# A change to a kernel

A Trainium2 kernel in raw Bass. Each change is traced through the code before it is run; then its result is given, and at the end why.

## The inputs

From the reference program:

~~~python
D_MODEL = 2048
BATCH = 1
SEQ = 256
DEPTH = 1
HEAD_DIM = 64
Q_BLOCK = 128
A_GROUPS = ((128, 1), (512, 4), (2048, 16))
A_HEADS_PER_GROUP = 4
A_HEADS = A_HEADS_PER_GROUP * len(A_GROUPS)
B_HEADS = 8
B_KV_HEADS = 2
B_WINDOW = 128
C_HEADS = 12
C_KV_HEADS = 2
CMP_BLOCK = 32
CMP_STRIDE = 16
CMP_HIDDEN = 256
SLC_BLOCK = 64
SLC_TOPK = 16
C_WINDOW = 512
N_BRANCHES = 3
D_FF = 5632
RMS_EPS = 1e-6
NEG_INF = -1e30
A_OUT = A_HEADS_PER_GROUP * HEAD_DIM
B_OUT = B_HEADS * HEAD_DIM
C_OUT = C_HEADS * HEAD_DIM
A_QKV_COLS = 3 * A_HEADS * HEAD_DIM
B_Q_COLS = B_HEADS * HEAD_DIM
B_KV_COLS = 2 * B_KV_HEADS * HEAD_DIM
C_Q_COLS = C_HEADS * HEAD_DIM
C_KV_COLS = 6 * C_KV_HEADS * HEAD_DIM
C_GATE_COLS = 3 * C_HEADS
GATE_COLS = N_BRANCHES * D_MODEL
IN_COLS = A_QKV_COLS + B_Q_COLS + B_KV_COLS + C_Q_COLS + C_KV_COLS + C_GATE_COLS + GATE_COLS
DEPTH_2 = 2
GRID_W = 64
D_MIX = D_MODEL
N_MIXERS = 4
D_GROUP = D_MIX // N_MIXERS
N_NA_HEADS = D_GROUP // HEAD_DIM
def setup_inputs(seed=0):
    out = dict(first_inputs(seed))
    for name, value in second_inputs(seed + 1).items():
        if name != "x":
            out[name + "_2"] = value
    return out
def setup_inputs(seed=0):
    import zlib
    import numpy as np
    out = dict(_drawn_inputs(seed))
    spreads = {}
    factors = {'qk_gain': 3.149,
     'sinks': 8.0,
     'cmp_pos': 8.0,
     'ffn2_norm': 2.83,
     'norm_g_2': 8.0,
     'b_ada_2': 7.006,
     'na_rel_bias_2': 8.0,
     'conv_b_2': 8.0,
     'conv_ln_g_2': 8.0,
     'conv_ln_b_2': 8.0,
     'final_g_2': 5.523}
    for name, (base, spread) in spreads.items():
        noise = np.random.default_rng([zlib.crc32(name.encode()), seed]).standard_normal(out[name].shape)
        drawn = base * np.exp(spread * noise) if base else spread * noise
        out[name] = __import__('jax').numpy.asarray(drawn.astype(out[name].dtype))
    for name, factor in factors.items():
        out[name] = (out[name] * factor).astype(out[name].dtype)
    return out
~~~

## The kernel

This version passes the check below. Parts that the changes do not touch are left out, as marked.

~~~python
from contextlib import ExitStack
from math import prod
import numpy as np
import concourse.bass as bass
from concourse import mybir
F32 = mybir.dt.float32
F32R = mybir.dt.float32r
ALU = mybir.AluOpType
ACT = mybir.ActivationFunctionType
AXX = mybir.AxisListType.X
P = 128
S = 256
# ... lines 13 to 113 left out
    def tiles(keep, dist=d):
# ... lines 115 to 118 left out
                                tiles(d >= 0)], axis=1))
    dc = t[:, None] - (CMP_STRIDE * np.arange(NCMP) + CMP_END)[None, :]
    put("cdist", np.concatenate([np.where(dc >= 0, dc, NEG)[:P], np.where(dc >= 0, dc, NEG)[P:]], 1))
    put("cmask", np.concatenate([(dc >= 0)[:P], (dc >= 0)[P:]], 1).astype(float))
    half = DH // 2
    inv = np.float32(10000.0) ** (-np.arange(half, dtype=np.float32) / np.float32(half))
    ang = (t.astype(np.float32)[:, None] * inv[None, :]).astype(np.float64)
    put("cos", np.cos(ang).T[p % half])
    put("sin", np.sin(ang).T[p % half] * np.where(p % DH < half, -1.0, 1.0)[:, None])
    dts = (t[None, :] - t[:, None]).astype(float)
    put("dpos", np.concatenate([np.maximum(dts, 0)[:P], np.maximum(dts, 0)[P:]], 1))
    put("dneg", np.concatenate([np.maximum(-dts, 0)[:P], np.maximum(-dts, 0)[P:]], 1))
    a = 2 * np.pi * np.outer(p, p) / P
    put("dft", np.concatenate([np.cos(a), np.sin(a)], 1))
    a = 2 * np.pi * (np.outer(t, t) % S) / S
    n = 1 / np.sqrt(S * P)
    put("dcos", np.concatenate([n * np.cos(a)[:P, :HALF], n * np.cos(a)[P:, :HALF]], 1))
    put("dsin", np.concatenate([-n * np.sin(a)[:P, :HALF], -n * np.sin(a)[P:, :HALF]], 1))
    col = p % DH
    start = np.clip(col - 8, 0, DH - 16)
    kc = np.arange(DH)
    put("wmask", np.where((kc[None] >= start[:, None]) & (kc[None] < start[:, None] + 16), 0.0, -1e30))
    return c
PARAM_TILES = [
    [("ffn1_norm", 16)],
    [("mix_norm", 16), ("ffn2_norm", 16), ("cmp_pos", 32), ("qk_gain", 6), ("norm_g_2", 32)],
    [("b_ada_2", 96), ("c_2", 16)],
    [("conv_w_2a", 124)], [("conv_w_2b", 124)],
    [("conv_b_2", 8), ("conv_ln_g_2", 8), ("conv_ln_b_2", 8)],
]
PCOL, _at = {}, 0
for _tile in PARAM_TILES:
    for _name, _w in _tile:
        PCOL[_name] = _at
        _at += _w
PARAMS = _at
SCR = 2 * SLAB
AT = 2 * SLAB
SILU = AT + 2 * FC * S
ADA_RING = SILU + 2 * WN
ADA_ACC = ADA_RING + 2 * SLAB
QK, VN, OSP = 0, 25 * S, 48
GT = VN + TT * 9 * P
SQ, LN, RS, VRAW = GT, GT + 1024, GT + 2048, GT + 3072
CRAW, CBLK, CHID = GT + 4096, GT + 4608, GT + 5568
CTMP = CHID + 4 * 2 * NCMP
CRAWH = CTMP + S
W2C = GT + 8192
SQ_SPLIT = GT + 9216
OT = GT + 48 * S
EB = OT + 4 * S
EW, PW = (6 * P, 12 * P), (6 * P, 12 * P)
PT = EB + sum(EW)
DIST = PT + sum(PW)
LQ, LV = 0, 16 * S
FX = LV + 2 * TT * 4 * P
LG = FX + 4 * S
CT = LG + 16 * S
UPAD = CT + 8 * S
UW = S + TAPS - 1
CY = UPAD + 4 * UW
NB = CY + 4 * S
LSQ = NB + 48 * DH
LT1, LT2 = LSQ + 1024, LSQ + 2048
LEB = LT2 + 1024
LPT = LEB + 2048
TAP0, TAPN = 5, 8
GATED = NB
RUN = 5 * 31 + DH
ODD = LT2 + 768
LATE_AT = SILU
UN = max(DIST + MIX_END - BASE_END, ADA_ACC + 2 * WN)
LNX = LPT
YRS = LPT + 512
TAIL = 3
FINAL_PARTS = ((0, 0, 1024), (0, 1024, 2048), (1, 0, 512), (1, 512, 1024), (1, 1024, 1536), (1, 1536, 2048))
LGT = 8192
MSP = GT + 16 * S
GATE_B, FINAL_B, DIAG, RES = 0, 8192, CT, CY
assert YRS + S <= LATE_AT and FINAL_B + D <= CT and DIAG + 2 * WN <= UPAD
# ... lines 199 to 204 stand in the diff
RAW_END = RAW_GROUPS * DC // KC
MASKED = RAW_END + 4
TURN_AT, ROUND_AT, REST_AT = 13, (18, 27, 28), (23, 30, 31)
assert RAW + 2 * DC * XW <= UPAD and RAW + (2 * DC - 4) * XW <= DIAG
class Signal:
    def __init__(self, handle, marks, final):
        self.handle, self.marks, self.final, self.n = handle, marks, final, 0
    def mark(self, *key):
        key = key[0] if len(key) == 1 else key
        self.n += 1
        self.marks[key] = self.n
        return self.handle, 1
    def after(self, *key):
        key = key[0] if len(key) == 1 else key
        return self.handle, self.marks[key] if self.final else 1
def build(nc, a, out, const, marks, final):
    ctx = ExitStack()
    with ctx:
        def sb(name, shape):
            return ctx.enter_context(nc.sbuf_tensor(name, shape, F32))
        def sbr(name, shape):
            return ctx.enter_context(nc.sbuf_tensor(name, shape, F32R))
        def sem(name):
            return ctx.enter_context(nc.semaphore(name))
        def signal(name):
            return Signal(sem(name), marks.setdefault(name, {}), final)
        x = sb("x_res", [P, TT, D])
        hx_at = nc.sbuf_base
        hx = sbr("h_split", [P, 2, DC, S])
        kcs = sb("kcs", [P, 3, NCMP])
        stage = sb("stage", [P, RING, SLAB])
        base = sb("base_consts", [P, BASE_END])
        par = sb("params", [P, PARAMS])
        mod = sb("mod", [P, 2, 48])
        ascale = sb("ascale", [P, 2, DC])
        ssq = sb("ssq", [P, 2, TT, 4])
        meansq = sb("meansq", [P, 2, TT])
        root = sb("root", [P, 2, TT])
        newton = sb("newton", [P, 3, TT])
        rstd = sb("rstd", [P, 6, TT])
        half_rstd = sb("half_rstd", [P, TT])
        rstd_b = sb("rstd_b", [P, S])
        cact = sb("cact", [P, DC])
        sinks = sb("sinks_b", [P, 8])
        logit = sb("logit_b", [P, 4, 8])
        negmax = sb("negmax", [P, 2, 6])
        den = sb("den", [P, 2, 6])
        rden = sb("rden", [P, 2, 6])
        gn = sb("gn", [P, TT, 36])
        kc = sb("kc", [P, NCMP])
        vc = sb("vc", [P, 2, DH])
        arena_pad = (-(-hx_at // 32) * 32 - -(-nc.sbuf_base // 32) * 32) % 256 // 4
        arena = sb("arena", [P, arena_pad + SHIFT + 3 * 2 * SLAB + UN])
        arena_at = nc.sbuf_base - (SHIFT + 3 * 2 * SLAB + UN) * 4
        h_plain = nc.alloc_sbuf_tensor_at("h_plain", [P, 2, DC, S], F32, offset=hx_at)
        def over(name, shape, dtype, at):
            return nc.alloc_sbuf_tensor_at(name, shape, dtype, offset=arena_at + 4 * at)
        ws = over("split_slabs", [P, SPLIT_FFN, 2, SLAB], F32R, 0)
        narrow_ws = over("narrow_split_slabs", [P, SPLIT_MIX, 2, SLAB], F32R, SHIFT)
        u_at = SHIFT + 3 * 2 * SLAB
        U = over("U", [P, UN], F32, u_at)
        ats = over("act_split", [P, 2, FC * S], F32R, u_at + AT - SHIFT)
        blocks_r = sbr("blocks_split", [P, P])
        squares_split = over("squares_split", [P, 2, 2, 2 * S], F32R, u_at + SQ_SPLIT)
        raw_views = [(nc.alloc_sbuf_tensor_at("raw_split_0", [P, DC * S + DC * XW], F32R, offset=hx_at),
                      nc.alloc_sbuf_tensor_at("raw_plain_0", [P, DC * S + DC * XW], F32, offset=hx_at), DC * S),
                     (over("raw_split_1", [P, 2 * DC * XW], F32R, u_at + RAW), over("raw_plain_1", [P, 2 * DC * XW], F32, u_at + RAW), DC * XW)]
        raw_last = over("raw_split_last", [P, XW], F32R, u_at + SILU)
        shift_out = sb("shift_out", [P, 2])
        norm_split = over("norm_split", [P, 2, 2, 2 * S], F32R, u_at + LEB)
        osp = over("heads_split", [P, 12, 2, S], F32R, u_at + OSP)
        msp = over("merged_split", [P, 2, DC, S], F32R, u_at + MSP)
        ps = ctx.enter_context(nc.psum_tensor("ps", [P, 8, 512], F32))
        def u(start, *shape):
            v = U[0:shape[0], start:start + prod(shape[1:])]
            if len(shape) == 3:
                v = v.rearrange("p (a b) -> p a b", a=shape[1])
            if len(shape) == 4:
                v = v.rearrange("p (a b c) -> p a b c", a=shape[1], b=shape[2])
            return v
# ... lines 285 to 303 left out
        lq, lv = u(LQ, P, 16, S), u(LV, P, 2 * TT, 4, P)
# ... lines 305 to 434 left out
        for n, parts in enumerate(slabs):
# ... lines 436 to 446 left out
        nth, nth_pool, nth_vec, slot, before, _user, _k = {}, {}, {}, {}, {}, {}, 0
# ... lines 448 to 501 left out
        def segment(bank, col, ecol, n, q, k, half, T, dist, slope):
            return dict(bank=bank, col=col, ecol=ecol, n=n, half=half, dist=dist, slope=slope,
# ... lines 504 to 506 left out
        def units_mix():
# ... lines 508 to 548 left out
            for i, un in enumerate(units):
# ... lines 550 to 557 left out
        def rows_of(j):
            return slice(j * DH, j * DH + DH)
# ... lines 560 to 566 left out
        partners = {10 + k: u(at, P, 2, S) for k, at in enumerate((LSQ, LSQ + 512, LEB + 512, LEB + 1536))}
# ... lines 568 to 581 left out
        for k, name in enumerate(("conv_b_2", "conv_ln_g_2", "conv_ln_b_2")):
# ... lines 583 to 596 left out
        def _(sp):
# ... lines 598 to 635 left out
            def load_partners(l, q):
                half, c = DH // 2, 8 + 2 * (q - 10)
                sp.wait_ge(evacuated, G_LAY[l] + q + 1)
                for p in range(0, P, half):
                    other = p + half if p % DH < half else p - half
                    sp.dma_start(partners[q][p:p + half], lq[other:other + half, c:c + 2, :]).then_inc(partner_in, 16)
# ... lines 642 to 709 left out
        def _(pe):
            mm = nc.tensor.matmul
# ... lines 712 to 714 left out
            def split_passes(bank, n, moving, first, last, chunks=KC, width=W2, col0=0, outs=2):
                w = [slab_part(n, i, chunks * width).rearrange("p (c w) -> p c w", c=chunks) for i in range(2)]
                pe.wait_ge(hi_done, nth[n])
                for c in range(outs):
                    for kk in range(chunks):
                        for i in range(2):
                            at = col0 + c * P
                            mm(bank[:, c * S:(c + 1) * S], w[0][:, kk, at:at + P], moving(kk, i),
                               start=first and c == 0 and kk == 0 and i == 0, stop=False)
                pe.wait_ge(*slab_split(n))
                for c in range(outs):
                    for kk in range(chunks):
                        at = col0 + c * P
                        ins = mm(bank[:, c * S:(c + 1) * S], w[1][:, kk, at:at + P], moving(kk, 0),
                                 start=False, stop=last and c == outs - 1 and kk == chunks - 1)
                return ins
            def value_passes(bank, n, k):
                w = [slab_part(n, i, KC * W2).rearrange("p (c w) -> p c w", c=KC) for i in range(2)]
                pe.wait_ge(hi_done, nth[n])
                for T in range(TT):
                    for kk in range(KC):
                        for i in range(2):
                            mm(bank[:, T * W2:(T + 1) * W2], hx[:, i, KC * k + kk, T * P:(T + 1) * P], w[0][:, kk, :],
                               start=k + T + kk + i == 0, stop=False)
                pe.wait_ge(*slab_split(n))
                for T in range(TT):
                    for kk in range(KC):
                        ins = mm(bank[:, T * W2:(T + 1) * W2], hx[:, 0, KC * k + kk, T * P:(T + 1) * P], w[1][:, kk, :],
# ... lines 743 to 762 left out
            def head_gates(g, n):
# ... lines 764 to 766 left out
                for kk in range(DC):
                    for i in range(2):
                        mm(acc(g)[0:CGW, 0:S], w[0][:, kk, :], hx[:, i, kk, :], start=kk + i == 0, stop=False)
                pe.wait_ge(*slab_split(n))
                for kk in range(DC):
                    ins = mm(acc(g)[0:CGW, 0:S], w[1][:, kk, :], hx[:, 0, kk, :], start=False, stop=kk == DC - 1)
                ins.then_inc(slab_done, 1)
            def raw_product(l, q):
                r, g, n = 3 + l, G_LAY[l] + q, S_LAY[l] + 4 * q
                pe.wait_ge(evacuated, g - 1)
                for k in range(4):
# ... lines 778 to 781 left out
                    for c in range(2):
                        for kk in range(KC):
                            for i in range(2):
                                mm(raw_out(l, q, c), w[0][:, kk, c * P:(c + 1) * P], raw_part(l, i, KC * k + kk),
                                   start=k + kk + i == 0, stop=False)
                    pe.wait_ge(*slab_split(n + k))
                    for c in range(2):
                        for kk in range(KC):
                            last = mm(raw_out(l, q, c), w[1][:, kk, c * P:(c + 1) * P], raw_part(l, 0, KC * k + kk),
# ... lines 791 to 799 left out
                if q == 0:
                    pe.wait_ge(*vec_out.after("rdiag", l))
                    mm(ps[:, 5, 0:S], ones, u(LNX, P, S), start=True, stop=True).then_inc(*pe_out.mark("scales", l))
# ... lines 803 to 807 left out
            def first_product(g, n, r):
                def passes(k, which, i, first=False, last=False):
                    w = slab_part(n + k, which).rearrange("p (c w) -> p c w", c=KC)
                    for c in range(2):
                        for kk in range(KC):
                            ins = mm(acc(g)[:, c * S:(c + 1) * S], w[:, kk, c * P:(c + 1) * P], hx[:, i, KC * k + kk, :],
# ... lines 814 to 830 left out
            def wide_passes(pair, n, stationary, first, last):
                w = [slab_part(n, i).rearrange("p (c w) -> p c w", c=WK) for i in range(2)]
                pe.wait_ge(hi_done, nth[n])
                for kk in range(WK):
                    for T in range(TT):
                        for i in range(2):
                            mm(ps[:, 2 * pair + T, :], stationary(kk, i)[:, T * P:(T + 1) * P], w[0][:, kk, :],
                               start=first and kk == 0 and i == 0, stop=False)
                pe.wait_ge(*slab_split(n))
                for kk in range(WK):
                    for T in range(TT):
                        ins = mm(ps[:, 2 * pair + T, :], stationary(kk, 0)[:, T * P:(T + 1) * P], w[1][:, kk, :],
                                 start=False, stop=last and kk == WK - 1)
                ins.then_inc(slab_done, 1)
            def opening_passes(pair, n):
                w = [slab_part(n, i).rearrange("p (c w) -> p c w", c=WK) for i in range(2)]
                def sweep(i, k, first=False):
                    for kk in range(WK):
                        for T in range(TT):
                            ins = mm(ps[:, 2 * pair + T, :], hx[:, k, kk, T * P:(T + 1) * P], w[i][:, kk, :],
# ... lines 851 to 860 left out
            def last_passes(pair, n, stationary, r):
                w = [slab_part(n, i).rearrange("p (c w) -> p c w", c=WK) for i in range(2)]
                pe.wait_ge(hi_done, nth[n])
                for T in range(TT):
                    for kk in range(WK):
                        for i in range(2):
                            mm(ps[:, 2 * pair + T, :], stationary(kk, i)[:, T * P:(T + 1) * P], w[0][:, kk, :], start=False, stop=False)
                    if T == 0:
                        pe.wait_ge(*slab_split(n))
                    for kk in range(WK):
                        ins = mm(ps[:, 2 * pair + T, :], stationary(kk, 0)[:, T * P:(T + 1) * P], w[1][:, kk, :],
                                 start=False, stop=kk == WK - 1)
                    ins.then_inc(*(token_half.mark(r) if T == 0 else (slab_done, 1)))
            def tail_passes(pair, n, stationary, r):
                for T in range(TT):
                    for k in range(TAIL):
# ... lines 877 to 879 left out
                        for kk in range(WK):
                            for i in range(2):
                                mm(ps[:, 2 * pair + T, :], stationary(k, kk, i)[:, T * P:(T + 1) * P], w[0][:, kk, :], start=False, stop=False)
                        if T == 0:
                            pe.wait_ge(*slab_split(n + k))
                        for kk in range(WK):
                            ins = mm(ps[:, 2 * pair + T, :], stationary(k, kk, 0)[:, T * P:(T + 1) * P], w[1][:, kk, :],
# ... lines 887 to 916 left out
            def ada_fold(f):
                pe.wait_ge(const_in, 16)
                pe.wait_ge(ada_summed, ADA_GROUPS * (f + 1))
                mm(ps[:, 4, 0:16 * ADA_GROUPS], fold, ada_sums, start=True, stop=True).then_inc(ada_folded, 1)
# ... lines 921 to 984 left out
            def proj_lag(p):
                if p in NORMED:
# ... lines 987 to 990 left out
                    mm(ps[:, 5, 0:n * S], blocks_r[:, :], squares_split[:, p % 2, 0, 0:n * S], start=True, stop=False)
                    mm(ps[:, 5, 0:n * S], blocks_r[:, :], squares_split[:, p % 2, 1, 0:n * S], start=False, stop=True
# ... lines 993 to 999 left out
            def compression(p):
                if CMP_P0 <= p < CMP_P0 + CMP_STEPS:
# ... lines 1002 to 1004 left out
                    for q in range(2):
                        n = proj_at(p) + 4 + q
                        pe.wait_ge(*slab_loaded(n))
                        for kk in range(KC):
                            c = KC * (2 * half + q) + kk
                            last = mm(ps[hidden_rows(c % 2), 4, kv * W2:(kv + 1) * W2], u(CBLK + kv * 480, P, DC, 30)[:, c, :],
                                      stage_view(n, KC, W2)[:, kk, :], start=c < 2, stop=c >= DC - 2)
                        last.then_inc(slab_done, 1)
                if p == CMP_P0 + CMP_STEPS + 1:
                    pe.wait_ge(*act_out.after("chid"))
                    for j in range(2):
                        r = hidden_rows(j)
                        for k in range(4):
                            last = mm(ps[:, 4, 30 * k:30 * k + 30], u(CRAWH, P, 4, P)[r, k, :], ident[r, r],
# ... lines 1019 to 1022 left out
                if p == CMP_P0 + CMP_STEPS + 2:
                    pe.wait_ge(*act_out.after("hid"))
                    pe.wait_ge(mix_in, MIXC)
                    for g in range(2):
                        for hc in range(2):
                            mm(ps[g * DH:(g + 1) * DH, 6, 64:64 + NCMP], w2[:, 0, hc, :], hid[:, hc, g, :], start=hc == 0, stop=hc == 1)
                    for g in range(2):
                        for hc in range(2):
                            last = mm(ps[0:NCMP, 6, 128 + g * DH:128 + (g + 1) * DH], hid[:, 2 + hc, g, :], w2[:, 1, hc, :],
                                      start=hc == 0, stop=hc == 1)
                    last.then_inc(*pe_out.mark("kcvc"))
                if p == CMP_P0 + CMP_STEPS + 3:
                    pe.wait_ge(*act_out.after("kcsq"))
                    mm(ps[:, 4, 0:NCMP], blocks, kcs[:, 0, :], start=True, stop=True).then_inc(*pe_out.mark("kcstat"))
            first_product(G_MIX, S_MIX, 1)
            pe.wait_ge(*vec_out.after("rdiag"))
            mm(ps[:, 5, 0:S], ones, u(LN, P, S), start=True, stop=True).then_inc(*pe_out.mark("rstd_b"))
            for p in range(1, PROJ):
                if p in VALUES:
                    value_product(G_MIX + p, proj_at(p))
                else:
                    product(G_MIX + p, proj_at(p))
                proj_lag(p - 1)
                compression(p)
            gg, sA = G_MIX + PROJ, S_GATES
            head_gates(gg, S_CG)
            proj_lag(PROJ - 1)
            def scores_of(un):
                key, segs = un["key"], un["segs"]
                if un["prev"] is not None:
                    pe.wait_ge(*biased.after(un["prev"]))
                for seg in segs:
                    if seg is segs[-1] and seg["bank"] == 5:
                        pe.wait_ge(*scores.after(key, "first"))
                    last = mm(ps[:, seg["bank"], seg["col"]:seg["col"] + seg["n"]], seg["q"], seg["k"], start=True, stop=True)
                    if seg is segs[0] and seg["bank"] == 5:
                        last.then_inc(*scores.mark(key, "first"))
                last.then_inc(*scores.mark(key))
            def transposes_of(un):
                pe.wait_ge(*probs.after(un["key"]))
                if un["prev"] is not None:
                    pe.wait_ge(*ptc.after(un["prev"]))
                for i, b in enumerate(un["blocks"]):
                    last = transpose(pt_bank(i)[0:b["n"], :], un["E"][:, b["col"]:b["col"] + b["n"]])
                last.then_inc(*ptr.mark(un["key"]))
            def values_of(un):
                pe.wait_ge(*ptc.after(un["key"]))
                if un["prev"] is not None:
                    pe.wait_ge(*o_out.after(un["prev"]))
                for i, b in enumerate(un["blocks"]):
                    last = mm(o_at(un)[rows_of(b["half"])], b["v"], un["pT"][0:b["n"], i * P:(i + 1) * P], start=b["first"], stop=b["last"])
                last.then_inc(*pv.mark(un["key"]))
            def na_scores(l, c):
                pe.wait_ge(*(biased.after("na", l, 2 * c - 1) if c else vec_out.after("pad", l)))
                for i, T in enumerate((1, 0)):
                    for j in range(2):
                        last = mm(ps[:, 4 + j, i * S:(i + 1) * S], lq[rows_of(j), c, T * P:(T + 1) * P], lq[rows_of(j), 4 + c, :],
                                  start=True, stop=True)
                last.then_inc(*scores.mark("na", l, c))
            def na_transposes(l, hh):
                pe.wait_ge(*probs.after("na", l, hh))
                if hh:
                    pe.wait_ge(*ptc.after("na", l, hh - 1))
                for T in range(TT):
                    for kb in range(TT):
                        at = (1 - T) * S + kb * P
                        last = transpose(ps[:, 1, (2 * T + kb) * P:(2 * T + kb + 1) * P], na_e[:, hh % 2, at:at + P])
                last.then_inc(*ptr.mark("na", l, hh))
            def na_values(l, c):
                pe.wait_ge(*ptc.after("na", l, 2 * c + 1))
                if c:
                    pe.wait_ge(*o_out.after("na", l, c - 1))
                for T in range(TT):
                    for kb in range(TT):
                        for j in range(2):
                            at = (2 * T + kb) * P
                            last = mm(ps[rows_of(j), 3, T * P:(T + 1) * P], lv[:, kb, c, rows_of(j)], na_pt[j][:, at:at + P],
                                      start=kb == 0, stop=kb == TT - 1)
                last.then_inc(*pv.mark("na", l, c))
            def ret_scores(l, c):
                pe.wait_ge(*(biased.after("ret", l, 2 * c - 1) if c else biased.after("na", l, 7)))
                for st in range(TT):
                    for j in range(2):
                        last = mm(ps[:, 4 + j, st * S:(st + 1) * S], lq[rows_of(j), 12 + c, st * P:(st + 1) * P], lq[rows_of(j), 8 + c, :],
                                  start=True, stop=True)
                last.then_inc(*scores.mark("ret", l, c))
            def ret_values(l, c):
                pe.wait_ge(*biased.after("ret", l, 2 * c + 1))
                pe.wait_ge(*(o_out.after("ret", l, c - 1) if c else o_out.after("na", l, 3)))
                for st in range(TT):
                    for j in range(2):
# ... lines 1114 to 1119 stand in the diff
                    if step == 1:
                        pe.wait_ge(*act_out.after("gn"))
                    if step - 1 < SHALLOW:
                        transposes_of(first[step - 1])
                else:
                    pe.wait_ge(*act_out.after("pln", LAST_NORMED))
                    scores_of(first[0])
            def between_steps(step):
                if step - 2 >= SHALLOW:
                    transposes_of(first[step - 2])
                if step - 3 >= SHALLOW:
                    values_of(first[step - 3])
                if 0 < step < len(first):
                    scores_of(first[step])
            for step in range(len(first)):
                if step == 0:
                    pe.wait_ge(*vec_out.after("qk", 6))
                    pe.wait_ge(evacuated, G_MIX + 10)
                if step == 4:
                    pe.wait_ge(*vec_out.after("qk", TURNED_V))
                    pe.wait_ge(*act_out.after("vn"))
                if step == 12:
                    pe.wait_ge(*vec_out.after("qk", LAST_NORMED))
                    pe.wait_ge(evacuated, G_MIX + PROJ)
                    pe.wait_ge(*vec_out.after("kc"))
                between_steps(step)
                product(gg + 1 + step, sA + 4 * step, midway=step)
                if step == 0:
                    pe.wait_ge(evacuated, gg + 1)
                    pe.wait_ge(*act_out.after("vn"))
                    for T in range(TT):
                        last = transpose(ps[:, 7, T * 36:T * 36 + 36], u(CTMP, 36, S)[:, T * P:(T + 1) * P])
                    last.then_inc(*pe_out.mark("gn"))
                elif step - 1 < SHALLOW:
                    values_of(first[step - 1])
            between_steps(len(first))
            def heads(c):
                return lambda kk, i: osp[:, c + kk, i, :]
            g, n = gg + 1 + GATES, sA + 4 * GATES
            pe.wait_ge(*heads_ready.after(0))
            for _k in range(4):
                for half in range(2):
                    pe.wait_ge(evacuated, g - 1)
                    last = split_passes(acc(g), n, heads(0), True, True, chunks=2, width=512, col0=half * W2)
                    last.then_inc(*((slab_done, 1) if half == 1 else part_done.mark(g)))
                    g += 1
                n += 1
                if _k == 0:
                    values_of(first[-2])
                    transposes_of(first[-1])
                if _k == 1:
                    values_of(first[-1])
            pe.wait_ge(*heads_ready.after(2))
            for _k in range(8):
                pe.wait_ge(evacuated, g - 1)
                split_passes(acc(g), n, heads(2), True, True).then_inc(slab_done, 1)
                g += 1
                n += 1
            for _k in range(8):
                pe.wait_ge(evacuated, g - 1)
                for q in range(2):
                    if _k == 0:
                        pe.wait_ge(*heads_ready.after(4 + q))
                    split_passes(acc(g), n, heads(6 + 3 * q), q == 0, q == 1, chunks=3
                                 ).then_inc(slab_done, 1)
                    n += 1
                g += 1
            for p in range(OUTG):
                pe.wait_ge(evacuated, g + p - 1)
                for q in range(8):
                    if p == 0:
                        pe.wait_ge(*merged_ready.after(q))
                    merged_ = lambda kk, i, q=q: msp[:, i, WK * q + kk, :]
                    if (p, q) == (OUTG - 1, 7):
                        last_passes(PAIR[g + p], n, merged_, 2)
                    else:
                        wide_passes(PAIR[g + p], n, merged_, q == 0, q == 7)
                    n += 1
            ffn(1, S_F2, G_F2, 2)
            for l in range(2):
                s0, g0 = S_LAY[l], G_LAY[l]
                for p in range(PIECE):
                    if p in (10, 12, 14, 16):
                        na_scores(l, (p - 10) // 2)
                    if p in (18, 20, 22, 24):
                        if p == 18:
# ... lines 1206 to 1211 stand in the diff
                        product(g0 + p, s0 + 4 * p, normed=3 + l)
                    elif p in (8, 9):
                        value_product(g0 + p, s0 + 4 * p)
                    elif p in (14, 15):
                        value_product(g0 + p, s0 + 4 * p, na_head=(l, p - 11))
                    else:
                        product(g0 + p, s0 + 4 * p, na_head=(l, p - 11) if 10 < p <= 18 else None)
                    if p in (12, 14, 16, 18):
                        if p == 12:
                            pe.wait_ge(evacuated, g0 + 10)
                        na_values(l, (p - 12) // 2)
                    if p in (19, 21, 23, 25):
                        ret_values(l, (p - 19) // 2)
                    if 19 <= p < 23:
                        c = p - 19
                        pe.wait_ge(*vec_out.after("fp", l, c))
                        if c > 0:
                            pe.wait_ge(*vec_out.after("fy", l, c - 1))
                        fp = u(LT1, P, TT, 2, P)
                        for i, (part, tab) in enumerate(((0, "dcos"), (1, "dsin"))):
                            for T in range(TT):
                                last = mm(ps[:, 7, i * S:i * S + HALF], fp[:, T, part, :], cst(tab)[:, T * HALF:(T + 1) * HALF],
                                          start=i == 0 and T == 0, stop=i == 1 and T == 1)
                        last.then_inc(*pe_out.mark("fy", l, c))
                    if 18 <= p < 22:
                        c = p - 18
                        if p == 18 and l == 0:
                            pe.wait_ge(late_in, 16)
                        if c > 0:
                            pe.wait_ge(*vec_out.after("fp", l, c - 1))
                        else:
                            pe.wait_ge(evacuated, g0 + 18)
                        for T in range(TT):
                            last = mm(ps[:, 6, T * S:(T + 1) * S], fx[:, c, T * P:(T + 1) * P], cst("dft"), start=True, stop=True)
                        last.then_inc(*pe_out.mark("fp", l, c))
                    if p == 21:
                        pe.wait_ge(*vec_out.after("ysum", l))
                        mm(ps[:, 1, 0:S], ones, yrs, start=True, stop=True).then_inc(*pe_out.mark("mean", l))
                    if p == 23:
                        pe.wait_ge(*vec_out.after("qsum", l))
                        mm(ps[:, 1, 0:S], ones, yrs, start=True, stop=True).then_inc(*pe_out.mark("var", l))
                g, n = g0 + PIECE, s0 + 4 * PIECE
                def head_norms():
                    for c in range(2):
                        pe.wait_ge(*act_out.after("rsq", l, c))
                        mm(ps[:, 6 + c, :], blocks_r[:, :], norm_split[:, c, 0, :], start=True, stop=False)
                        pe.wait_ge(*vec_out.after("rsq_low", l, c))
                        mm(ps[:, 6 + c, :], blocks_r[:, :], norm_split[:, c, 1, :], start=False, stop=True).then_inc(*pe_out.mark("rstat", l, c))
                def square_product(k, moving):
                    pe.wait_ge(*slab_loaded(n + k))
                    pe.wait_ge(evacuated, g + k - 1)
                    for c in range(2):
                        for j in range(4):
                            last = mm(acc(g + k)[:, c * S:(c + 1) * S], stage_view(n + k, KC, W2)[:, j, c * P:(c + 1) * P],
                                      moving[:, j, :], start=j == 0, stop=j == 3)
                    last.then_inc(slab_done, 1)
                pe.wait_ge(*vec_out.after("fy", l, 3))
                square_product(0, fx)
                head_norms()
                square_product(1, fx)
                pe.wait_ge(*act_out.after("csilu", l))
                square_product(2, cy)
                square_product(3, cy)
                g, n = g + 4, n + 4
                for p, q0, q1 in OUT_ORDER:
                    if q0 == 0:
                        pe.wait_ge(evacuated, g + p - 1)
                    for q in range(q0, q1):
                        if p == 0 and q in (0, 4, 6):
                            pe.wait_ge(*h_ready.after("cat", l, {0: 0, 4: 1, 6: 2}[q]))
                        cat = lambda kk, i, q=q: hx[:, i, WK * q + kk, :]
                        if (l, p) == (1, OUTG - 1) and q >= 8 - TAIL:
                            if q == 8 - TAIL:
                                tail_passes(PAIR[g + p], n, lambda k, kk, i, q=q: hx[:, i, WK * (q + k) + kk, :], 5)
                        elif (p, q) == (OUTG - 1, 7):
                            last_passes(PAIR[g + p], n, cat, 4 + l)
                        else:
                            wide_passes(PAIR[g + p], n, cat, q == 0, q == 7)
                        n += 1
                        if l == 0 and (p, q) == (OUTG - 1, 3):
# ... lines 1292 to 1295 left out
        def _(act):
# ... lines 1297 to 1483 left out
            def exps(un):
                act.wait_ge(*biased.after(un["key"]))
                T = un["T"]
                for i, (col, n) in enumerate(un["softmax"]):
# ... lines 1488 to 1490 left out
            def pt_copies(un):
# ... lines 1492 to 1498 left out
                if full < count:
                    bank = (1, 7, 5)[full // 4]
                    last = fn(pT[0:NCMP, full * P:count * P], ps[0:NCMP, bank, 0:(count - full) * P], ACT.Copy)
# ... lines 1502 to 1640 left out
        def _(dve):
# ... lines 1642 to 1657 left out
            def finish(T):
# ... lines 1659 to 1668 left out
                for k, (t, lo, hi) in enumerate(FINAL_PARTS):
# ... lines 1670 to 1907 left out
            for p in range(PROJ + 1):
                if p < PROJ:
                    bank = acc(G_MIX + p)
                    dve.wait_ge(slab_done, proj_at(p) + 4)
                    done = None
                    if p in VALUES:
                        for T in range(TT):
                            done = v.tensor_scalar(vn[:, T, VALUES[p]:VALUES[p] + 2, :], bank[:, T * W2:(T + 1) * W2].rearrange("p (c d) -> p c d", c=2),
                                                   rstd[:, 1, T:T + 1], None, ALU.mult)
                    if p == TURNED_V:
                        done = v.tensor_copy(u(VRAW, P, S), bank[:, S:2 * S])
                    if p in NORMED:
                        c0, n, _ = NORMED[p]
                        done = v.tensor_tensor(qk[:, c0:c0 + n, :], bank[:, 0:n * S].rearrange("p (c s) -> p c s", c=n), by_token(n), ALU.mult)
                    if p == CMP_GROUP:
                        done = v.tensor_tensor(u(CRAW, P, 2, S), bank.rearrange("p (c s) -> p c s", c=2), by_token(2), ALU.mult)
# ... lines 1924 to 1965 left out
            def bias_of(un):
# ... lines 1967 to 1973 left out
                for seg in un["segs"]:
                    last = v.scalar_tensor_tensor(E[:, seg["ecol"]:seg["ecol"] + seg["n"]], seg["dist"], -seg["slope"],
                                                  ps[:, seg["bank"], seg["col"]:seg["col"] + seg["n"]], ALU.mult, ALU.add)
# ... lines 1977 to 1985 left out
            def scale_rows(un):
                E, T = un["E"], un["T"]
                for i, (col, n) in enumerate(un["softmax"]):
# ... lines 1989 to 2105 left out
            for l in range(2):
# ... lines 2107 to 2154 left out
                def evacuate(q):
                    bank, k2 = acc(g0 + q), acc(g0 + q).rearrange("p (c s) -> p c s", c=2)
# ... lines 2157 to 2164 left out
                    elif q in (4, 5):
                        ins = v.tensor_scalar(lq[:, c2:c2 + 2, :], k2, DH ** -0.5, None, ALU.mult)
                    elif q in (6, 7):
                        ins = v.tensor_copy(lq[:, 4 + c2:6 + c2, :], k2)
                    elif q in (8, 9, 14, 15):
                        which = 0 if q < 10 else TT
                        ins = v.tensor_copy(lv[:, which:which + TT, c2:c2 + 2, :], bank.rearrange("p (t c d) -> p t c d", t=TT, c=2))
                    elif q in (10, 11):
                        ins = v.tensor_scalar(lq[:, 8 + c2:10 + c2, :], k2, DH ** -0.5, None, ALU.mult)
                    elif q in (12, 13):
                        ins = v.tensor_copy(lq[:, 12 + c2:14 + c2, :], k2)
# ... lines 2176 to 2212 left out
                def rotate(q):
                    c = 8 + 2 * (q - 10)
                    pair = lq[:, c:c + 2, :]
# ... lines 2216 to 2395 left out
~~~

## The check

Each version is built for the chip and then run in the instruction-level simulator with its race detector on. The run must end, and the outputs must be finite and agree with the reference within bounds. A version can fail by a data race, a semaphore race, a deadlock, NaN or inf, wrong values, a read of memory that it has not written, or a refusal by the build. The simulator fills memory that was never written with NaN and refuses most reads of bytes that still belong to an earlier tile.

## Change 1, to the kernel above

~~~diff
--- before.py
+++ after.py
@@ -199,6 +199,7 @@
 assert RES + TT * D <= LSQ
 assert LATE_AT + CONST_COLS - MIX_END <= UN
 RAW_GROUPS = 2
+PAIRED = {12: (1, 5), 17: (3, 7), 19: (12, 8), 22: (14, 10), 24: (15, 11)}
 XW = S + 2
 RAW = LV - 64
 RAW_BY_POOL = (0, 1, 6, 8, 10)
@@ -1114,6 +1115,9 @@
                         last = mm(ps[rows_of(j), 3, 0:S], lv[:, TT + st, c, rows_of(j)], ret_e[:, j, st * S:(st + 1) * S],
                                   start=st == 0, stop=st == TT - 1)
                 last.then_inc(*pv.mark("ret", l, c))
+            def half_rows_pair(q, k):
+                for j in range(2):
+                    mm(ps[:, 7, 392 + 56 * j:448 + 56 * j], lq[rows_of(j), q, 0:P], lq[rows_of(j), k, 0:56], start=True, stop=True)
             first = units_mix()
             def product_midway(step):
                 if step > 0:
@@ -1206,6 +1210,8 @@
                             pe.wait_ge(*vec_out.after("rotq", l, 13))
                             pe.wait_ge(evacuated, g0 + 16)
                         ret_scores(l, (p - 18) // 2)
+                    if p in PAIRED:
+                        half_rows_pair(*PAIRED[p])
                     if p < RAW_GROUPS:
                         raw_product(l, p)
                     elif p == RAW_GROUPS:
~~~

### Trace

1. The diff, hunk by hunk.
 - Hunk 1 adds `PAIRED`, a dict from piece number p to two column indices of `lq`: 12:(1,5), 17:(3,7), 19:(12,8), 22:(14,10), 24:(15,11).
 - Hunk 2 adds `half_rows_pair(q, k)` on the TensorE queue. It issues two matmuls into `ps[:, 7, 392 + 56*j : 448 + 56*j]`, with stationary `lq[rows_of(j), q, 0:P]` and moving `lq[rows_of(j), k, 0:56]`. There is no wait and no increment.
 - Hunk 3 calls it in the `for p in range(PIECE)` loop, after the optional `na_scores` and `ret_scores` and before the piece's product, for both l = 0 and l = 1.

2. Shapes and legality. `rows_of(j)` is `slice(j*64, j*64+64)`. For j=0 the operands sit on partitions 0-63, for j=1 on 64-127. K=64, M=128, N=56. Outputs are columns 392:448 and 448:504 of bank 7, ending below 512, so each stays in one bank. Both operands are SBUF and the output is PSUM fp32, all legal for TensorE.

3. Are the `lq` columns written before the read? At p=12, `na_scores(l, 1)` directly in front reads `lq[.., 1, ..]` and `lq[.., 5, ..]`, the same columns. At p=17, columns 3 and 7 were read by `na_scores(l, 3)` at p=16. At p=19, columns 12 and 8 were read by `ret_scores(l, 0)` at p=18, behind `vec_out.after("rotq", l, 13)`. At p=22 and p=24, `ret_scores(l, 2)` and `ret_scores(l, 3)` read (14,10) and (15,11) immediately before. The operand data are present.

4. Do the new bytes damage live data? The `fy` matmuls write `ps[:, 7, i*S : i*S+HALF]`. The `dcos` and `dsin` tables are each two HALF-wide parts, and with HALF=129 the columns are 0:129 and 256:385. Columns 392:504 are disjoint. `start=True` clears the has_written bits of the whole bank, not its data. Each `fy` group is issued contiguously in program order, with no pair inside it, and opens with its own start, so no accumulation is cut. Nothing printed reads 392:504. Values are therefore not the danger.

5. Do the two new matmuls conflict with each other? With j=0 on input rows 0-63 and j=1 on rows 64-127, they occupy different row tiles of the array. Both write all 128 partitions of bank 7, hence every quadrant. The Trainium skill's PSUM page says different row tiles cannot access one bank at the same time, that software must synchronise them, and that measured writes of at least 4 fp32 columns raise the collision error. Here each writes 56 columns. The TensorE page adds that matmuls on separate row groups run concurrently, starting about 4 ns apart. Their in-order starts and ends do not separate them. Disjoint columns do not help either, since the conflict is by bank and quadrant.

6. Is there an ordering line between them? The loop body is one `mm` with no `then_inc`, followed at once by the next. No other instruction stands between. Compare `na_scores`, which writes `ps[:, 4 + j, ...]`, so each row half has its own bank, and `ret_scores` likewise. In `scores_of`, where the last segment lands in bank 5, the code issues `pe.wait_ge(*scores.after(key, "first"))` on its own earlier matmul. The new helper has neither separate banks nor such a wait. The conflict stays open at the very first call, p=12, l=0.

7. Compression also places row halves in bank 4, via `ident[r, r]`; lines 1019-1022 are left out, so whether a wait separates j=0 from j=1 there cannot be read. It does not close step 6.

8. Is there a second conflict with VectorE? At p=21 the loop issues `fy` for c=2, marking `pe_out("fy", l, 2)`; ScalarE and VectorE then drain bank 7 and VectorE marks `vec_out("fy", l, 2)`. TensorE waits on that mark only at p=22's own `fy`, after the new pair. `ret_scores(l, 2)` at p=22 waits on `biased.after("ret", l, 3)`. Whether that follows the drain depends on unprinted VectorE order. At p=24 the pair likewise has no wait for `vec_out("fy", l, 3)`. A TensorE write beside a VectorE read of bank 7 is possible here, but less certain than step 6.

9. No semaphore count changes, so no wait moves and no deadlock arises. No buffer is allocated.

10. Ranking: the row-tile pair in bank 7 comes first, at p=12 of layer 0, on every schedule; the possible overlap with VectorE's bank 7 read comes later. The forecast is an unordered PSUM bank conflict reported by the race detector.

Verdict before the run: it fails with a data race (chance of passing: 5 in 100).

### Result

The version failed with a data race.

~~~text
PsumBankConflict: PSUM bank conflict (core 0): PE WRITE(ps) and the earlier PE WRITE(ps) both use PSUM bank 7, partitions 0-31, and nothing orders them: the earlier instruction is PE instruction #13142 and engine PE is only synchronized with PE instructions through #13061. PSUM collision: two Tensor Engine matmuls from different row tiles (stationary operands at SBUF partitions 0 and 64, tiling mode 64x128) write the same PSUM bank quadrant (partitions 0-127 and 0-127) without ordering. The PE array runs different row tiles of one tiling mode concurrently; on trn2 this is NRT error 1004 (PSUM_COLLISION) at 4 or more fp32 columns per matmul and silently wrong sums at 1-2 columns.
Prior Instruction I-19155 :  PE Matmult out=[dt.float32@ps_set+3976:[[4096, 128], [1, 56]]] in=[dt.float32@U_52_set+1280:[[28672, 64], [1, 56]], dt.float32@U_52_set+256:[[28672, 64], [1, 128]]] start_tensor_calc=True stop_tensor_calc=True tile_size=(64, 128) tile_position=(0, 0) 
Current Instruction I-19156 :  PE Matmult out=[dt.float32@ps_set+4032:[[4096, 128], [1, 56]]] in=[dt.float32@U_52_set+1836288:[[28672, 64], [1, 56]], dt.float32@U_52_set+1835264:[[28672, 64], [1, 128]]] start_tensor_calc=True stop_tensor_calc=True tile_size=(64, 128) tile_position=(64, 0) 
~~~

## Trying a fix

Steps 5 and 6 found it: PE #13142 and the next matmul, from partitions 0 and 64, write bank 7. The repair supplies a `pe_out` mark and wait between halves, and orders p=22 and p=24 after the VectorE drains that step 8 doubts.

~~~diff
--- before.py
+++ after.py
@@ -1116,7 +1116,11 @@
                                   start=st == 0, stop=st == TT - 1)
                 last.then_inc(*pv.mark("ret", l, c))
-            def half_rows_pair(q, k):
+            def half_rows_pair(l, q, k):
                 for j in range(2):
-                    mm(ps[:, 7, 392 + 56 * j:448 + 56 * j], lq[rows_of(j), q, 0:P], lq[rows_of(j), k, 0:56], start=True, stop=True)
+                    if j:
+                        pe.wait_ge(*pe_out.after("pair", l, q))
+                    last = mm(ps[:, 7, 392 + 56 * j:448 + 56 * j], lq[rows_of(j), q, 0:P], lq[rows_of(j), k, 0:56], start=True, stop=True)
+                    if j == 0:
+                        last.then_inc(*pe_out.mark("pair", l, q))
             first = units_mix()
             def product_midway(step):
@@ -1211,6 +1215,8 @@
                             pe.wait_ge(evacuated, g0 + 16)
                         ret_scores(l, (p - 18) // 2)
-                    if p in PAIRED:
-                        half_rows_pair(*PAIRED[p])
+                    if p in PAIRED and p != 22:
+                        if p == 24:
+                            pe.wait_ge(*vec_out.after("fy", l, 3))
+                        half_rows_pair(l, *PAIRED[p])
                     if p < RAW_GROUPS:
                         raw_product(l, p)
@@ -1234,4 +1240,6 @@
                         if c > 0:
                             pe.wait_ge(*vec_out.after("fy", l, c - 1))
+                        if p == 22:
+                            half_rows_pair(l, *PAIRED[p])
                         fp = u(LT1, P, TT, 2, P)
                         for i, (part, tab) in enumerate(((0, "dcos"), (1, "dsin"))):
~~~

Each second half now waits for the first one's completion, as `scores_of` does in bank 5. The p=22 pair sits behind the existing wait for `fy` 2, so that wait moves nowhere. The new wait at p=24 could deadlock if the left-out VectorE code drains `fy` 3 only after piece 24; the lag of the earlier drains makes that unlikely. The added marks are recounted by `Signal`. Chance of passing: 84 in 100.

The patched version passed the check.

The run confirms that the patched version passes; it was not run on a chip. The mark and wait cure the row-tile conflict and give up the overlap of the two halves. Moving the p=22 pair and adding the wait at p=24 answer step 8's doubt, but no run tested either alone, so one or both may be more order than needed. The forecast's lag argument rests on left-out VectorE lines. A wait for `fy` 2 before the p=22 pair at its old place was not run.

## Why change 1 failed

The deciding rule is in the message and in the Trainium skill's PSUM page: different row tiles of one tiling mode may not write one bank and quadrant at once, and software must order them. Before the change, `na_scores` and `ret_scores` gave each row half its own bank, and `scores_of` waited on its own first matmul where a segment lands in bank 5. On a chip the fault does harm: the page measures error 1004 at 4 or more columns.

The trace in hindsight. The forecast was right, and steps 5 and 6 decided it, down to the first call at p=12. Step 4 takes HALF=129 from a definition that is left out, and its claim of no live data in columns 392:504 covers printed lines only. Step 7 stays open, since lines 1019 to 1022 and `hidden_rows` are not printed. Step 8 rests on unprinted VectorE lines, and the failing run stopped before p=22. The patched version orders both pairs behind the `fy` drains, so its pass does not settle whether the overlap was real.

To carry over. When a change adds matmuls that run in different row tiles of one tiling mode, check that no two of them write the same quadrant of one PSUM bank, or that a wait or an explicit drain orders them; disjoint columns and TensorE program order are not enough.
